# A change to a kernel

A Trainium2 kernel in Tile. Each change is traced through the code before it is run; then its result is given, and at the end why.

## The inputs

From the reference program:

~~~python
D_MODEL = 1024
BATCH = 1
SEQ = 128
DEPTH = 1
DEC_BATCH = 1
DEC_SEQ = 512
PAST_LEN = 128
GRID_W = 64
HEAD_DIM = 64
A_HEADS = 8
A_KV_HEADS = 2
B_HEADS = 8
A_WIDTH = A_HEADS * HEAD_DIM
A_KV_WIDTH = A_KV_HEADS * HEAD_DIM
B_WIDTH = B_HEADS * HEAD_DIM
D_FF = 4 * D_MODEL
WIN_H = 8
WIN_W = 16
Q_BLOCK = 128
ROPE_BASE = 10000.0
ROPE_PAIRS = HEAD_DIM // 4
RMS_EPS = 1e-6
N_MOD = 6
IN_SPLITS = (A_WIDTH, A_KV_WIDTH, A_KV_WIDTH, B_WIDTH, B_WIDTH, B_WIDTH, D_MODEL, D_MODEL)
IN_WIDTH = sum(IN_SPLITS)
SPLIT_POINTS = tuple(int(i) for i in np.cumsum(IN_SPLITS)[:-1])
NEG_INF = -1e30
kernel_name = 'hybrid_dit_gqa_natten_prefix_step'
_drawn_inputs = setup_inputs
def setup_inputs(seed: int = 0) -> dict:
    key = jax.random.key(seed)
    ks = jax.random.split(key, 24)
    nrm = jax.random.normal
    f32 = jnp.float32
    d = D_MODEL
    return {
        'x_prompt': nrm(ks[0], (BATCH, SEQ, d), f32),
        'x_sample': nrm(ks[1], (DEC_BATCH, DEC_SEQ, d), f32),
        'cache_a_k': nrm(ks[2], (DEC_BATCH, DEPTH, PAST_LEN, A_KV_HEADS, HEAD_DIM), f32),
        'cache_a_v': nrm(ks[3], (DEC_BATCH, DEPTH, PAST_LEN, A_KV_HEADS, HEAD_DIM), f32),
        'cache_b_k': nrm(ks[4], (DEC_BATCH, DEPTH, PAST_LEN, B_HEADS, HEAD_DIM), f32),
        'cache_b_v': nrm(ks[5], (DEC_BATCH, DEPTH, PAST_LEN, B_HEADS, HEAD_DIM), f32),
        'c': nrm(ks[6], (DEC_BATCH, d), f32),
        'c_ctx': nrm(ks[7], (d,), f32),
        'w_mod': nrm(ks[8], (DEPTH, d, N_MOD * d), f32) * (0.5 * d ** -0.5),
        'b_mod': nrm(ks[9], (DEPTH, N_MOD * d), f32) * 0.01,
        'norm1_g': 1.0 + 0.01 * nrm(ks[10], (DEPTH, d), f32),
        'norm2_g': 1.0 + 0.01 * nrm(ks[11], (DEPTH, d), f32),
        'w_in': nrm(ks[12], (DEPTH, d, IN_WIDTH), f32) * d ** -0.5,
        'q_norm_g': 1.0 + 0.01 * nrm(ks[13], (DEPTH, HEAD_DIM), f32),
        'k_norm_g': 1.0 + 0.01 * nrm(ks[14], (DEPTH, HEAD_DIM), f32),
        'nat_bias': nrm(ks[15], (DEPTH, B_HEADS, 2 * WIN_H - 1, 2 * WIN_W - 1), f32) * 0.1,
        'w_br_a': nrm(ks[16], (DEPTH, A_WIDTH, d), f32) * A_WIDTH ** -0.5,
        'w_br_b': nrm(ks[17], (DEPTH, B_WIDTH, d), f32) * B_WIDTH ** -0.5,
        'w_out': nrm(ks[18], (DEPTH, d, d), f32) * d ** -0.5,
        'w_mlp_in': nrm(ks[19], (DEPTH, d, D_FF), f32) * d ** -0.5,
        'w_mlp_out': nrm(ks[20], (DEPTH, D_FF, d), f32) * D_FF ** -0.5,
        'final_norm_g': 1.0 + 0.01 * nrm(ks[21], (d,), f32),
    }
def setup_inputs(seed=0):
    import zlib
    import numpy as np
    out = dict(_drawn_inputs(seed))
    spreads = {}
    factors = {'cache_a_k': 8.0,
     'cache_a_v': 8.0,
     'cache_b_k': 5.364,
     'cache_b_v': 4.339,
     'b_mod': 3.775,
     'norm1_g': 6.096,
     'norm2_g': 8.0,
     'q_norm_g': 8.0,
     'k_norm_g': 5.818,
     'nat_bias': 8.0,
     'final_norm_g': 5.519}
    for name, (base, spread) in spreads.items():
        noise = np.random.default_rng([zlib.crc32(name.encode()), seed]).standard_normal(out[name].shape)
        drawn = base * np.exp(spread * noise) if base else spread * noise
        out[name] = __import__('jax').numpy.asarray(drawn.astype(out[name].dtype))
    for name, factor in factors.items():
        out[name] = (out[name] * factor).astype(out[name].dtype)
    return out
~~~

## The kernel

This version passes the check below.

~~~python
import math
from contextlib import ExitStack
import numpy as np
import concourse.bass as bass
import concourse.tile as tile
from concourse import mybir
from concourse._compat import with_exitstack
F32 = mybir.dt.float32
F32R = mybir.dt.float32r
AF = mybir.ActivationFunctionType
OP = mybir.AluOpType
AX = mybir.AxisListType
P = 128
NT = 640
HT = 320
KT = 8
EPS = 1e-6
FIRST = (4, 5, 0)
AFILL = (1, 10, 2, 6, 3, 14)
BFILL = (11, 7, 15, 12, 8, 16, 13, 9, 17)
NR = 9
STEP = 1900
MANUAL = False
NG = 1
NBIAS = 1280
HALVES = (slice(0, HT), slice(HT, NT))
@with_exitstack
def trunk_layer(ctx: ExitStack, tc: tile.TileContext, xT, cT, cRow, wmodA, wmodB, bmod, gains, qkg, tabs, consts,
                cacheK, cacheV, bias, w_in, w_br, w_out, w1, w2, yT, akT, avT, bkT, bvT):
    nc = tc.nc
    PE, ACT, DVE = nc.tensor, nc.scalar, nc.vector
    if MANUAL:
        ctx.enter_context(tc.manual_schedule())
    cst = ctx.enter_context(tc.tile_pool(name="cst", bufs=1))
    sp = ctx.enter_context(tc.tile_pool(name="sp", bufs=1))
    wp = ctx.enter_context(tc.tile_pool(name="wp", bufs=1))
    hp_ = ctx.enter_context(tc.tile_pool(name="hp", bufs=1))
    pp = ctx.enter_context(tc.tile_pool(name="pp", bufs=1, space=bass.MemoryType.PSUM))
    phase = ExitStack()
    ctx.callback(phase.close)
    cur = {}
    def open_phase(name, nu):
        phase.close()
        cur["p"] = phase.enter_context(tc.tile_pool(name=name, bufs=1, reuse_waits="tile"))
        cur["nu"] = nu
        return cur["p"]
    def u(name, dt=F32):
        return cur["p"].tile([P, NT], dt, tag="u", bufs=cur["nu"], name=name)
    def u512(name, dt=F32, bufs=6):
        return cur["p"].tile([P, 512], dt, tag="r", bufs=bufs, name=name)
    def h_pair(name):
        return tuple(hp_.tile([P, NT], F32R, tag="h", bufs=16, name=name + x) for x in "hl")
    def o_tile(name, dt=F32):
        return hp_.tile([P, NT], dt, tag="o", bufs=9, name=name)
    def v_tile(name):
        return cur["p"].tile([P, NT], F32R, tag="v", bufs=26, name=name)
    def small(name, n=2, bufs=24):
        return sp.tile([P, n], F32, tag=f"s{n}", bufs=bufs, name=name)
    def ps_g():
        return pp.tile([P, 512], F32, tag="g", bufs=NG, name="pg")
    def ps_s():
        return pp.tile([P, 2, 512], F32, tag="s", bufs=2, name="pss")
    def ps_t():
        return pp.tile([P, 512], F32, tag="t", bufs=3 - NG, name="pt")
    def ps_o():
        return pp.tile([P, 512], F32, tag="o", bufs=1, name="po")
    def r32(ap):
        return ap.bitcast(F32)
    ACT.preload_act_table_set("natural_log_exp_and_others")
    p0 = open_phase("p0", 13)
    cc = cst.tile([P, KT, 2], F32, name="cc")
    nc.sync.dma_start(cc, cT)
    con = cst.tile([P, 2 * P + 2], F32, name="con")
    nc.sync.dma_start(con, consts)
    ident, blk, sel = con[:, 0:P], con[:, P:2 * P], con[0:4, 2 * P:2 * P + 2]
    gn = cst.tile([P, 3, KT], F32, name="gn")
    nc.sync.dma_start(gn, gains)
    bm = cst.tile([P, 48], F32, name="bm")
    nc.sync.dma_start(bm, bmod)
    qk_g = cst.tile([P, 2], F32, name="qk_g")
    nc.sync.dma_start(qk_g, qkg)
    ones = cst.tile([P, P], F32, name="ones")
    DVE.memset(ones, 1.0 / 1024.0)
    eps = cst.tile([P, 1], F32, name="eps")
    DVE.memset(eps, EPS)
    xs = []
    for f in range(KT):
        x = u(f"x{f}")
        nc.sync.dma_start(x, xT[:, f, :])
        xs.append(x)
    sc_e = cst.tile([P, KT, 2], F32, name="sc_e")
    ACT.activation(sc_e, cc, AF.Exp, scale=-1.0)
    DVE.tensor_scalar(sc_e, sc_e, 1.0, None, op0=OP.add)
    DVE.reciprocal(sc_e, sc_e)
    DVE.tensor_mul(sc_e, sc_e, cc)
    cst4 = cst.tile([P, KT, 4], F32R, name="cst4")
    ACT.activation(cst4[:, :, 0:2], sc_e, AF.Copy)
    DVE.tensor_sub(cst4[:, :, 2:4], sc_e, r32(cst4[:, :, 0:2]))
    b1 = cst.tile([P, 48], F32, name="b1")
    DVE.tensor_scalar(b1, bm, 1.0, None, op0=OP.add)
    def sq_add(acc, x, f, sl):
        if f == 0:
            ACT.activation(acc[:, sl], x[:, sl], AF.Square)
        else:
            q = u("sq")
            ACT.activation(q[:, sl], x[:, sl], AF.Square)
            DVE.tensor_add(acc[:, sl], acc[:, sl], q[:, sl])
    def rstd_half(acc, rstd, h):
        sl = HALVES[h]
        p = ps_t()
        PE.matmul(p[:, :HT], ones, acc[:, sl], start=True, stop=True)
        ACT.activation(rstd[:, sl], p[:, :HT], AF.Ln, bias=eps)
        ACT.activation(rstd[:, sl], rstd[:, sl], AF.Exp, scale=-0.5)
    acc = u("acc")
    rstd = u("rstd")
    for f in range(KT):
        sq_add(acc, xs[f], f, slice(0, NT))
    for h in range(2):
        rstd_half(acc, rstd, h)
    def w_order():
        for n in FIRST + AFILL:
            yield ("in", n), w_in[n]
        for n in BFILL:
            yield ("in", n), w_in[n]
        for n in range(KT):
            for key, src in ((("in", 18 + n), w_in[18 + n]), (("in", 26 + n), w_in[26 + n]), (("br", n), w_br[n])):
                if key[0] == "br" or key[1] not in BFILL:
                    yield key, src
        for n in range(KT):
            yield ("out", n), w_out[n]
        for c in range(4):
            for n in range(KT):
                yield ("w1", 8 * c + n), w1[8 * c + n]
            for n in range(KT):
                yield ("w2", 8 * c + n), w2[c, n]
    class Weights:
        def __init__(self):
            self.order = list(w_order())
            self.pos = {k: i for i, (k, _) in enumerate(self.order)}
            self.st, self.t = {}, {}
            self.nd = self.nc = self.live = 0
        def dma(self):
            if self.nd < len(self.order):
                st = wp.tile([P, KT, P], F32, tag="st", bufs=2, name="wst")
                nc.sync.dma_start(st, self.order[self.nd][1].rearrange("p (k n) -> p k n", k=KT))
                self.st[self.nd] = st
            self.nd += 1
        def conv(self):
            while self.nd <= min(self.nc + 1, len(self.order) - 1):
                self.dma()
            st = self.st.pop(self.nc)
            hi = wp.tile([P, KT, P], F32R, tag="wh", bufs=3, name="wh")
            lo = wp.tile([P, KT, P], F32R, tag="wl", bufs=3, name="wl")
            ACT.activation(hi, st, AF.Copy)
            DVE.tensor_sub(lo, st, r32(hi))
            self.t[self.nc] = (hi, lo)
            self.nc += 1
            self.live += 1
        def get(self, *key):
            i = self.pos[key]
            while self.nc <= i:
                self.conv()
            return self.t.pop(i)
        def done(self):
            self.live -= 1
            self.ahead()
        def ahead(self):
            if self.live < 3 and self.nc < len(self.order):
                self.conv()
    W = Weights()
    def gemm_k(ps, w, x, h, k, xk, first, last):
        wh, wl = w
        xh, xl = x[xk]
        sl = HALVES[h]
        PE.matmul(ps, wh[:, k], xh[:, sl], start=first, stop=False)
        PE.matmul(ps, wh[:, k], xl[:, sl], start=False, stop=False)
        PE.matmul(ps, wl[:, k], xh[:, sl], start=False, stop=last)
    def gemm(ps, w, x, h, ks=range(KT)):
        ks = list(ks)
        for i, k in enumerate(ks):
            gemm_k(ps, w, x, h, k, i if len(ks) < KT else k, i == 0, i == len(ks) - 1)
    def split(dst, src, sl=slice(None)):
        ACT.activation(dst[0][:, sl], src[:, sl], AF.Copy)
        DVE.tensor_sub(dst[1][:, sl], src[:, sl], r32(dst[0][:, sl]))
    SEGS = {0: ((slice(0, P), 0), (slice(P, HT), 1)), 1: ((slice(HT, NT), 1),)}
    def modulate(dst, xn, s, sh, h):
        hf = u("hf")
        for sl, g in SEGS[h]:
            ACT.activation(dst[0][:, sl], xn[:, sl], AF.Identity, scale=s[:, g:g + 1], bias=sh[:, g:g + 1])
            DVE.tensor_scalar(hf[:, sl], xn[:, sl], s[:, g:g + 1], sh[:, g:g + 1], op0=OP.mult, op1=OP.add)
        sl = HALVES[h]
        DVE.tensor_sub(dst[1][:, sl], hf[:, sl], r32(dst[0][:, sl]))
    W0 = [W.get("in", n) for n in FIRST]
    pa, pb = ps_s(), ps_s()
    g0, g1_ = ps_g(), ps_t()
    acc0 = [(pa[:, 0, :HT], pa[:, 1, :HT]), (pb[:, 0, :HT], pb[:, 1, :HT]), (g0[:, :HT], g1_[:, :HT])]
    H1 = []
    for f in range(KT):
        pm = ps_o()
        for q in range(4):
            st = p0.tile([P, 512], F32, tag="ms", bufs=6, name="ms")
            nc.sync.dma_start(st, wmodA[f, :, q * 512:(q + 1) * 512])
            mh = p0.tile([P, 512], F32R, tag="mh", bufs=5, name="mh")
            ml = p0.tile([P, 512], F32R, tag="ml", bufs=5, name="ml")
            ACT.activation(mh, st, AF.Copy)
            DVE.tensor_sub(ml, st, r32(mh))
            for kk in range(2):
                k = 2 * q + kk
                for w in (mh, ml):
                    PE.matmul(pm[0:4, :256], cst4[:, k], w[:, kk * 256:(kk + 1) * 256],
                              start=(k == 0 and w is mh), stop=(k == 7 and w is ml))
        mrow = p0.tile([4, 256], F32, tag="mrow", bufs=2, name="mrow")
        ACT.activation(mrow, pm[0:4, :256], AF.Copy)
        pt = ps_t()
        PE.matmul(pt[:, 0:2], mrow[:, 0:P], sel, start=True, stop=True)
        PE.matmul(pt[:, 2:4], mrow[:, P:2 * P], sel, start=True, stop=True)
        sh, s = small("sh1"), small("sc1")
        DVE.tensor_scalar(sh, pt[:, 0:2], bm[:, f:f + 1], None, op0=OP.add)
        DVE.tensor_scalar(s, pt[:, 2:4], b1[:, 8 + f:9 + f], gn[:, 0, f:f + 1], op0=OP.add, op1=OP.mult)
        xn = u("xn")
        DVE.tensor_mul(xn, xs[f], rstd)
        hp = h_pair(f"h{f}")
        for h in range(2):
            modulate(hp, xn, s, sh, h)
        H1.append(hp)
        for i in range(3):
            for h in range(2):
                gemm_k(acc0[i][h], W0[i], H1, h, f, f, f == 0, f == KT - 1)
    kp = open_phase("attn", 20)
    cos, sin = u512("cos", bufs=NR), u512("sin", bufs=NR)
    nc.sync.dma_start(cos, tabs[0])
    nc.sync.dma_start(sin, tabs[1])
    ck, cv = u("ck"), u("cv")
    nc.sync.dma_start(ck, cacheK)
    nc.sync.dma_start(cv, cacheV)
    SHUF = [(i + 16) % 32 for i in range(32)]
    def r_(name, dt=F32):
        return u512(name, dt, NR)
    def kt_tile(name):
        return kp.tile([P, 896], F32R, tag="k", bufs=8, name=name)
    def qk_norm(raw, g, h):
        sl = HALVES[h]
        sq = r_("qsq")
        ACT.activation(sq[:, :HT], raw[:, sl], AF.Square)
        pt = ps_t()
        PE.matmul(pt[:, :HT], blk, sq[:, :HT], start=True, stop=True)
        rs = r_("qrs")
        ACT.activation(rs[:, :HT], pt[:, :HT], AF.Ln, bias=eps)
        ACT.activation(rs[:, :HT], rs[:, :HT], AF.Exp, scale=-0.5)
        DVE.scalar_tensor_tensor(raw[:, sl], raw[:, sl], g, rs[:, :HT], op0=OP.mult, op1=OP.mult)
    def rope(raw):
        lat = raw[:, P:NT]
        rot, t = r_("rot"), r_("rt")
        DVE.stream_shuffle(rot, lat, SHUF)
        DVE.tensor_mul(rot, rot, sin)
        DVE.tensor_mul(t, lat, cos)
        DVE.tensor_add(lat, t, rot)
    def half(e):
        return slice(64 * e, 64 * e + 64)
    def q_part(qs, e, sl, src):
        ACT.activation(qs[half(e), sl], src[half(e)], AF.Copy, scale=0.125)
        DVE.scalar_tensor_tensor(qs[half(1 - e), sl], src[half(e)], 0.125, r32(qs[half(e), sl]),
                                 op0=OP.mult, op1=OP.subtract)
    def k_part(k, e, dst, src):
        s = src[half(e)]
        ACT.activation(k[0][half(e), dst], s, AF.Copy)
        DVE.tensor_sub(k[1][half(e), dst], s, r32(k[0][half(e), dst]))
    def k_dup(k, e, n):
        for t in k:
            nc.sync.dma_start(r32(t[half(1 - e), :n]), r32(t[half(e), :n]))
    def v_cols(v, t0, n):
        vv = v[:, t0 * 256:(t0 + n) * 256].rearrange("p (a b) -> p a b", b=P)
        return vv[:, :, 0:64], vv[:, :, 64:P]
    def v_stack(raw, cvp):
        v = kp.tile([P, 6 * 256], F32R, tag="V", bufs=2, name="vst")
        for t0, n in ((5, 1), (0, 4), (4, 1)):
            if t0 == 5:
                s = cvp
            else:
                s = ps_t()
                for j in range(n):
                    PE.transpose(s[:, j * P:(j + 1) * P], raw[:, (t0 + j) * P:(t0 + j + 1) * P], ident)
                s = s[:, :n * P]
            s = s.rearrange("p (a d) -> p a d", d=64)
            vh, vl = v_cols(v, t0, n)
            ACT.activation(vh, s, AF.Copy)
            DVE.tensor_sub(vl, s, r32(vh))
        return lambda t, e: v[:, t * 256 + e * P:t * 256 + (e + 1) * P]
    def p_split(pt, n):
        ph, pl = r_("ph", F32R), r_("pl", F32R)
        ACT.activation(ph[:, :n], pt[:, :n], AF.Copy)
        DVE.tensor_sub(pl[:, :n], pt[:, :n], r32(ph[:, :n]))
        return ph, pl
    def combine(dst, ps, n):
        t = r_("ct")
        ACT.activation(t[0:64, :n], ps[64:P], AF.Copy)
        DVE.tensor_add(dst, ps[0:64], t[0:64, :n])
    def normalise(p, sm):
        rc = small("rc", 1)
        DVE.reciprocal(rc, sm)
        DVE.tensor_scalar(p, p, rc, None, op0=OP.mult)
    class HeadA:
        nS, nT = 4, 5
        def __init__(self, hd):
            self.j, self.e, self.g = hd // 2, hd % 2, hd // 4
            self.need = ("aq", self.j)
        def S(self, qt):
            if qt == 0:
                self.p = []
            q = AQ[self.j][self.e][:, P + qt * P:P + (qt + 1) * P]
            kh, kl = AK[self.g]
            ps = ps_s()
            for j in range(2):
                c = slice(P + j * HT, P + (j + 1) * HT)
                PE.matmul(ps[:, j, :HT], q, kh[:, c], start=True, stop=False)
                PE.matmul(ps[:, j, :HT], q, kl[:, c], start=False, stop=True)
            p = u("pa")
            nm, sm = small("nm", 1), small("sm", 1)
            DVE.tensor_reduce(nm, ps[:, :, :HT], axis=AX.XY, op=OP.max, negate=True)
            ACT.activation(p.rearrange("p (a b) -> p a b", a=2), ps[:, :, :HT], AF.Exp, bias=nm, accum_out=sm)
            normalise(p, sm)
            self.p.append(p)
            return 540
        def T(self, t):
            pt = ps_t()
            for qt in range(4):
                PE.transpose(pt[:, qt * P:(qt + 1) * P], self.p[qt][:, t * P:(t + 1) * P], ident)
            ph, pl = p_split(pt, 512)
            def pv():
                if t == 0:
                    self.po = ps_o()
                v = AV(t + 1, self.g)
                PE.matmul(self.po, v, ph, start=(t == 0), stop=False)
                PE.matmul(self.po, v, pl, start=False, stop=(t == 4))
                if t == 4:
                    combine(AO[self.j][half(self.e), P:NT], self.po, 512)
                return 430
            return 250, pv
    BQ = ((P, 384, 1, 256), (P, 512, 0, 0), (384, 512, 0, 128), (512, 384, 1, 0))
    BL = (0, 0, 1, 2)
    BG = (((4, 0, 4),), ((0, 0, 2), (3, 2, 4)), ((1, 0, 3),), ((2, 1, 4),))
    class HeadB:
        nS, nT = 4, 4
        def __init__(self, hd):
            self.hd, self.j, self.e = hd, hd // 2, hd % 2
            self.need = ("b", self.j)
        def S(self, qt):
            if qt == 0:
                self.p = []
                self.bt = [u("bt") for _ in range(2)]
                for i in range(2):
                    nc.sync.dma_start(self.bt[i], bias[self.hd, :, i * NT:(i + 1) * NT])
            if qt % 2 == 0:
                self.ps = ps_s()
            ps = self.ps[:, qt % 2]
            kh, kl = BK[self.j][self.e]
            c0, w, bi, b0 = BQ[qt]
            q = BQS[self.j][self.e][:, P + qt * P:P + (qt + 1) * P]
            PE.matmul(ps[:, :w], q, kh[:, c0:c0 + w], start=True, stop=False)
            PE.matmul(ps[:, :w], q, kl[:, c0:c0 + w], start=False, stop=True)
            p = u("pb")
            mx, nm, sm = small("mx", 1), small("nm", 1), small("sm", 1)
            DVE.tensor_tensor_reduce(ps[:, :w], ps[:, :w], self.bt[bi][:, b0:b0 + w], 1.0, -3.0e38,
                                     OP.add, OP.max, accum_out=mx)
            DVE.tensor_scalar(nm, mx, -1.0, None, op0=OP.mult)
            ACT.activation(p[:, :w], ps[:, :w], AF.Exp, bias=nm, accum_out=sm)
            normalise(p[:, :w], sm)
            self.p.append(p)
            return 380
        def T(self, gi):
            pt = ps_t()
            c = 0
            for t, q0, q1 in BG[gi]:
                for qt in range(q0, q1):
                    k = (0, 0, 384, 256)[qt] if t == 4 else (P if qt < 2 else 0) + (t - BL[qt]) * P
                    PE.transpose(pt[:, c:c + P], self.p[qt][:, k:k + P], ident)
                    c += P
            ph, pl = p_split(pt, c)
            def pv():
                if gi == 0:
                    self.po = ps_o()
                c = 0
                for t, q0, q1 in BG[gi]:
                    n = (q1 - q0) * P
                    v = BV[self.j](5 if t == 4 else t + 1, self.e)
                    PE.matmul(self.po[:, q0 * P:q1 * P], v, ph[:, c:c + n], start=(gi == 0), stop=False)
                    PE.matmul(self.po[:, q0 * P:q1 * P], v, pl[:, c:c + n], start=False, stop=(gi == 3))
                    c += n
                if gi == 3:
                    combine(BO[self.j][half(self.e), P:NT], self.po, 512)
                return 400
            return 230, pv
    class CtxPair:
        nS, nT = 1, 1
        def __init__(self, mixer, j):
            self.mixer, self.j = mixer, j
            self.need = ("aq" if mixer == "a" else "b", j)
        def S(self, _):
            j = self.j
            if self.mixer == "a":
                qs, ks = AQ[j], (AK[j // 2],) * 2
            else:
                qs, ks = BQS[j], BK[j]
            ps = ps_s()
            for e in range(2):
                for i in range(2):
                    PE.matmul(ps[:, e, 0:256], qs[e][:, 0:P], ks[e][i][:, 0:256], start=(i == 0), stop=(i == 1))
            self.p = p = r_("pc")
            nm, sm, rc = small("cm"), small("cs"), small("cr")
            DVE.tensor_reduce(nm, ps[:, :, 0:P], axis=AX.X, op=OP.max, negate=True)
            for e in range(2):
                ACT.activation(p[:, e * P:(e + 1) * P], ps[:, e, 0:P], AF.Exp, bias=nm[:, e:e + 1],
                               accum_out=sm[:, e:e + 1])
            DVE.reciprocal(rc, sm)
            for e in range(2):
                DVE.tensor_scalar(p[:, e * P:(e + 1) * P], p[:, e * P:(e + 1) * P], rc[:, e:e + 1], None, op0=OP.mult)
            return 430
        def T(self, _):
            pt = ps_t()
            for e in range(2):
                PE.transpose(pt[:, e * P:(e + 1) * P], self.p[:, e * P:(e + 1) * P], ident)
            ph, pl = p_split(pt, 256)
            def pv():
                for e in range(1 if self.mixer == "a" else 2):
                    v, o = (AV(0, self.j // 2), AO) if self.mixer == "a" else (BV[self.j](0, e), BO)
                    po = ps_o()
                    PE.matmul(po[:, :256], v, ph[:, :256], start=True, stop=False)
                    PE.matmul(po[:, :256], v, pl[:, :256], start=False, stop=True)
                    for e2 in (0, 1) if self.mixer == "a" else (e,):
                        combine(o[self.j][half(e2), 0:P], po[:, e2 * P:(e2 + 1) * P], P)
                return 430
            return 110, pv
    AQ, BQS, BK, BV = {}, {}, {}, {}
    AO = [None] * 4
    BO = [None] * 4
    ready = set()
    def a_q_post(j, raw):
        for h in range(2):
            qk_norm(raw, qk_g[:, 0:1], h)
        rope(raw)
        AQ[j] = [u("qs", F32R) for _ in range(2)]
        for e in range(2):
            q_part(AQ[j][e], e, slice(0, NT), raw)
        ready.add(("aq", j))
    raws = []
    for i in range(3):
        raw = u("raw")
        for h in range(2):
            if h:
                DVE.tensor_copy(raw[:, HALVES[h]], acc0[i][h])
            else:
                ACT.activation(raw[:, HALVES[h]], acc0[i][h], AF.Copy)
        raws.append(raw)
    for _ in range(3):
        W.done()
    for h in range(2):
        qk_norm(raws[0], qk_g[:, 1:2], h)
    nc.sync.dma_start(akT, raws[0][:, 0:P])
    rope(raws[0])
    AK = []
    for e in range(2):
        k = (kt_tile("akh"), kt_tile("akl"))
        k_part(k, e, slice(NT, NT + P), ck[:, 0:P])
        k_part(k, e, slice(0, NT), raws[0])
        k_dup(k, e, NT + P)
        AK.append(k)
    a_q_post(0, raws[2])
    nc.sync.dma_start(avT, raws[1][:, 0:P])
    AV = v_stack(raws[1], cv[:, 0:P])
    def fill_tile(n):
        w = W.get("in", n)
        kind, j = ("aq", n) if n < 4 else ("bq", n - 6) if n < 10 else ("bk", n - 10) if n < 14 else ("bv", n - 14)
        raw = qs = ks = None
        for h in range(2):
            sl = HALVES[h]
            pg = ps_g()
            ps = pg[:, :HT]
            for k in range(KT):
                gemm_k(ps, w, H1, h, k, k, k == 0, k == KT - 1)
                yield 400
            if h == 1:
                W.done()
            if kind == "bq":
                if h == 0:
                    qs = [u("qs", F32R) for _ in range(2)]
                for e in range(2):
                    q_part(qs[e], e, sl, ps)
            else:
                if h == 0:
                    raw = u("raw")
                ACT.activation(raw[:, sl], ps, AF.Copy)
        if kind == "aq":
            a_q_post(j, raw)
        elif kind == "bq":
            BQS[j] = qs
        elif kind == "bk":
            nc.sync.dma_start(bkT[j], raw[:, 0:P])
            ckj = ck[:, (j + 1) * P:(j + 2) * P]
            BK[j] = []
            for e in range(2):
                k = (kt_tile("bkh"), kt_tile("bkl"))
                k_part(k, e, slice(P, 2 * P), ckj)
                k_part(k, e, slice(6 * P, 7 * P), ckj)
                k_part(k, e, slice(0, P), raw[:, 0:P])
                k_part(k, e, slice(2 * P, 6 * P), raw[:, P:NT])
                k_dup(k, e, 7 * P)
                BK[j].append(k)
        else:
            nc.sync.dma_start(bvT[j], raw[:, 0:P])
            BV[j] = v_stack(raw, cv[:, (j + 1) * P:(j + 2) * P])
            ready.add(("b", j))
    class Filler:
        def __init__(self):
            self.todo = list(AFILL + BFILL)
            self.allowed = len(AFILL)
            self.cur = None
            self.debt = 0
        def step(self):
            while True:
                if self.cur is None:
                    if not self.todo or not self.allowed:
                        return None
                    self.allowed -= 1
                    self.cur = fill_tile(self.todo.pop(0))
                c = next(self.cur, None)
                if c is not None:
                    return c
                self.cur = None
        def spend(self, ns):
            self.debt += ns
            while self.debt > 0:
                c = self.step()
                if c is None:
                    self.debt = 0
                    return
                self.debt -= c
        def until(self, what):
            while what not in ready and self.step() is not None:
                pass
            assert what in ready, what
    F = Filler()
    def attention(units):
        prev = pend = None
        for cur_u in units + [None]:
            if cur_u is not None:
                F.until(cur_u.need)
                if AO[cur_u.j] is None and not isinstance(cur_u, HeadB) and getattr(cur_u, "mixer", "a") == "a":
                    AO[cur_u.j] = o_tile(f"ao{cur_u.j}")
                elif isinstance(cur_u, HeadB) and BO[cur_u.j] is None:
                    BO[cur_u.j] = o_tile(f"bo{cur_u.j}")
                    F.allowed += 3
            steps = max(cur_u.nS if cur_u else 0, prev.nT if prev else 0)
            for i in range(steps):
                t, new = 0, None
                if prev is not None and i < prev.nT:
                    c, new = prev.T(i)
                    t += c
                if cur_u is not None and i < cur_u.nS:
                    t += cur_u.S(i)
                if pend is not None:
                    t += pend()
                pend = new
                F.spend(max(0, STEP - t))
            prev = cur_u
        if pend is not None:
            pend()
    units = []
    for j in range(4):
        units += [HeadA(2 * j), HeadA(2 * j + 1), CtxPair("a", j)]
    for j in range(4):
        units += [HeadB(2 * j), HeadB(2 * j + 1), CtxPair("b", j)]
    attention(units)
    mp = open_phase("late", 9)
    mods = cst.tile([P, 32, 2], F32, name="mods")
    def late_mods():
        cb = mp.tile([P, 2, 1024], F32, name="cb")
        for i in range(2):
            nc.sync.dma_start(cb[:, i], bass.AP(tensor=cRow.tensor, offset=cRow.offset + i * 1024,
                                                ap=[[0, P], [1, 1024]]))
            for q in range(2):
                c = cb[:, i, q * 512:(q + 1) * 512]
                t = mp.tile([P, 512], F32, tag="mt", bufs=1, name="cbt")
                ACT.activation(t, c, AF.Exp, scale=-1.0)
                ACT.activation(t, t, AF.Ln, bias=1.0)
                ACT.activation(t, t, AF.Exp, scale=-1.0)
                DVE.tensor_mul(c, c, t)
        for n in range(32):
            part = small("mp", 4, 4)
            for q in range(2):
                st = mp.tile([P, 512], F32, tag="ms", bufs=2, name="wmt")
                nc.sync.dma_start(st, wmodB[n, :, q * 512:(q + 1) * 512])
                for i in range(2):
                    t = mp.tile([P, 512], F32, tag="mt", bufs=1, name="mt")
                    DVE.scalar_tensor_tensor(t, st, 1.0, cb[:, i, q * 512:(q + 1) * 512], op0=OP.mult, op1=OP.mult,
                                             accum_out=part[:, 2 * q + i:2 * q + i + 1])
            DVE.tensor_add(mods[:, n], part[:, 0:2], part[:, 2:4])
            if 16 <= n < 24:
                DVE.tensor_scalar(mods[:, n], mods[:, n], b1[:, 16 + n:17 + n], gn[:, 1, n - 16:n - 15],
                                  op0=OP.add, op1=OP.mult)
            else:
                DVE.tensor_scalar(mods[:, n], mods[:, n], bm[:, 16 + n:17 + n], None, op0=OP.add)
            yield
    lm = late_mods()
    def mod(chunk, f):
        return mods[:, 8 * chunk + f]
    def sigmoid(ps):
        s = u("sg")
        ACT.activation(s[:, :HT], ps, AF.Exp, scale=-1.0)
        ACT.activation(s[:, :HT], s[:, :HT], AF.Ln, bias=1.0)
        ACT.activation(s[:, :HT], s[:, :HT], AF.Exp, scale=-1.0)
        return s
    class Units:
        n = 0
        def ps(self):
            self.n += 1
            if self.n % 3:
                if self.n % 3 == 1:
                    self.s = ps_s()
                return self.s[:, self.n % 3 - 1, :HT]
            return ps_g()[:, :HT]
    un = Units()
    AOS, BOS = [], []
    for j in range(4):
        for src, dst in ((AO[j], AOS), (BO[j], BOS)):
            d = (v_tile("osh"), o_tile("osl", F32R))
            split(d, src)
            dst.append(d)
    M = []
    for n in range(KT):
        wa, wb, wr = W.get("in", 18 + n), W.get("in", 26 + n), W.get("br", n)
        m = (v_tile("mh"), v_tile("ml"))
        sg = {}
        for i, w in enumerate((wa, wb)):
            for h in range(2):
                ps = un.ps()
                gemm(ps, w, H1, h)
                sg[i, h] = sigmoid(ps)
            W.done()
        for h in range(2):
            sl = HALVES[h]
            for i, src in enumerate((AOS, BOS)):
                ps = un.ps()
                gemm(ps, wr, src, h, range(4 * i, 4 * i + 4))
                DVE.tensor_mul(sg[i, h][:, :HT], ps, sg[i, h][:, :HT])
            DVE.tensor_add(sg[0, h][:, :HT], sg[0, h][:, :HT], sg[1, h][:, :HT])
            ACT.activation(m[0][:, sl], sg[0, h][:, :HT], AF.Copy)
            DVE.tensor_sub(m[1][:, sl], sg[0, h][:, :HT], r32(m[0][:, sl]))
        W.done()
        M.append(m)
        for _ in range(3):
            next(lm)
    def order(n, tail):
        a = [(i, h) for i in range(n - tail) for h in range(2)]
        return a + [(i, h) for h in range(2) for i in range(n - tail, n)]
    X1 = {}
    acc2 = u("acc2")
    Wt = {}
    for n, h in order(KT, 3):
        if n not in Wt:
            Wt[n] = W.get("out", n)
            X1[n] = o_tile(f"x1_{n}")
            nc.sync.dma_start(X1[n], xT[:, n, :])
        ps = un.ps()
        gemm(ps, Wt[n], M, h)
        if h:
            W.done()
        off = HALVES[h].start
        for sl, g in SEGS[h]:
            DVE.scalar_tensor_tensor(X1[n][:, sl], ps[:, sl.start - off:sl.stop - off], mod(0, n)[:, g:g + 1],
                                     X1[n][:, sl], op0=OP.mult, op1=OP.add)
        sq_add(acc2, X1[n], n, HALVES[h])
    rstd2 = u("rstd2")
    H2 = [h_pair(f"hh{f}") for f in range(KT)]
    for h in range(2):
        rstd_half(acc2, rstd2, h)
        for f in range(KT):
            xn = u("xn2")
            DVE.tensor_mul(xn[:, HALVES[h]], X1[f][:, HALVES[h]], rstd2[:, HALVES[h]])
            modulate(H2[f], xn, mod(2, f), mod(1, f), h)
    acc3 = u("acc3")
    for c in range(4):
        hid = [(v_tile("hidh"), v_tile("hidl")) for _ in range(KT)]
        Wt = {}
        units = [(i, h) for i in range(KT) for h in range(2)]
        if c == 0:
            units = [(i, h) for h in range(2) for i in range(3)] + units[6:]
        for n, h in units:
            if n not in Wt:
                Wt[n] = W.get("w1", 8 * c + n)
            ps = un.ps()
            gemm(ps, Wt[n], H2, h)
            if h:
                W.done()
            sl = HALVES[h]
            r = u("rl")
            ACT.activation(r[:, :HT], ps, AF.Relu)
            ACT.activation(hid[n][0][:, sl], r[:, :HT], AF.Square)
            DVE.tensor_mul(r[:, :HT], r[:, :HT], r[:, :HT])
            DVE.tensor_sub(hid[n][1][:, sl], r[:, :HT], r32(hid[n][0][:, sl]))
            if c == 0 and h == 0:
                next(lm)
        Wt = {}
        for n, h in order(KT, 3 if c == 3 else 0):
            if n not in Wt:
                Wt[n] = W.get("w2", 8 * c + n)
            ps = un.ps()
            gemm(ps, Wt[n], hid, h)
            if h:
                W.done()
            off = HALVES[h].start
            for sl, g in SEGS[h]:
                DVE.scalar_tensor_tensor(X1[n][:, sl], ps[:, sl.start - off:sl.stop - off], mod(3, n)[:, g:g + 1],
                                         X1[n][:, sl], op0=OP.mult, op1=OP.add)
            if c == 3:
                sq_add(acc3, X1[n], n, HALVES[h])
    rstd3 = u("rstd3")
    for h in range(2):
        rstd_half(acc3, rstd3, h)
        for f in range(KT):
            sl = HALVES[h]
            y = u("y")
            DVE.scalar_tensor_tensor(y[:, sl], X1[f][:, sl], gn[:, 2, f:f + 1], rstd3[:, sl], op0=OP.mult, op1=OP.mult)
            nc.sync.dma_start(yT[:, f, sl], y[:, sl])
def _tiles(w, n0, n1):
    K = w.shape[0]
    w = w[:, n0:n1].reshape(K // P, P, (n1 - n0) // P, P)
    return np.ascontiguousarray(w.transpose(2, 1, 0, 3)).reshape((n1 - n0) // P, P, K)
def _rope_tables():
    t = np.arange(512)
    col, row = t // 8, t % 8
    inv = (10000.0 ** (-np.arange(16, dtype=np.float64) / 16))
    ang = np.zeros((P, 512))
    sgn = np.zeros((P, 1))
    for p in range(P):
        d = p % 64
        ang[p] = (row if d < 32 else col) * inv[d % 16]
        sgn[p] = -1.0 if d % 32 < 16 else 1.0
    return np.stack([np.cos(ang), np.sin(ang) * sgn]).astype(np.float32)
def _bias_index():
    MASK, ZERO = 15 * 31, 15 * 31 + 1
    def block(qc0, kc0, kcn):
        q, k = np.arange(P)[:, None], np.arange(kcn * 8)[None, :]
        cq, rq = qc0 + q // 8, q % 8
        ck, rk = kc0 + k // 8, k % 8
        cs = np.clip(cq - 8, 0, 48)
        ok = (ck >= cs) & (ck < cs + 16)
        idx = (rk - rq + 7) * 31 + np.clip(ck - cq + 15, 0, 30)
        return np.where(ok, idx, MASK)
    z = np.full((P, P), ZERO)
    return np.concatenate([z, block(16, 0, 48), z, block(48, 32, 32), z, block(0, 0, 32)], axis=1)
def _host(i):
    a = {k: np.asarray(v) for k, v in i.items()}
    f = np.float32
    x = np.concatenate([a["x_prompt"][0], a["x_sample"][0].reshape(8, 64, 1024).transpose(1, 0, 2).reshape(512, 1024)])
    feat = lambda t: np.ascontiguousarray(t.T.reshape(KT, P, -1).transpose(1, 0, 2))
    cvec = np.stack([a["c_ctx"], a["c"][0]])
    wm = a["w_mod"][0]
    sh = _tiles(wm, 0, 1024).reshape(8, P, 8, P)
    sc = _tiles(wm, 1024, 2048).reshape(8, P, 8, P)
    wmodA = np.concatenate([sh, sc], axis=3).reshape(8, P, 2048)
    wmodB = np.ascontiguousarray(wm[:, 2048:].T).reshape(32, P, 1024)
    col = lambda v: np.ascontiguousarray(v.reshape(-1, P).T)
    gains = np.stack([col(a["norm1_g"][0]), col(a["norm2_g"][0]), col(a["final_norm_g"])], axis=1)
    qkg = np.stack([np.tile(a["q_norm_g"][0], 2), np.tile(a["k_norm_g"][0], 2)], axis=1)
    con = np.zeros((P, 2 * P + 2), f)
    con[:, 0:P] = np.eye(P)
    con[0:64, P:P + 64] = 1.0 / 64
    con[64:P, P + 64:2 * P] = 1.0 / 64
    for r in range(4):
        con[r, 2 * P + r % 2] = 1.0
    keys = np.concatenate([a["cache_a_k"][0, 0].reshape(P, P), a["cache_b_k"][0, 0].reshape(P, 512)], axis=1)
    cacheK = np.ascontiguousarray(keys.T.reshape(5, P, P).transpose(1, 0, 2)).reshape(P, NT)
    cacheV = np.concatenate([a["cache_a_v"][0, 0].reshape(P, P), a["cache_b_v"][0, 0].reshape(P, 512)], axis=1)
    nb = a["nat_bias"][0].reshape(8, 15 * 31)
    nb = np.concatenate([nb, np.tile(np.array([[-1e30, 0.0]], f), (8, 1))], axis=1)
    bias = nb[:, _bias_index()]
    wbr = np.concatenate([_tiles(a["w_br_a"][0], 0, 1024), _tiles(a["w_br_b"][0], 0, 1024)], axis=2)
    w2 = a["w_mlp_out"][0].reshape(4, 1024, 1024)
    arrays = dict(
        xT=feat(x), cT=feat(cvec), cRow=cvec, wmodA=wmodA, wmodB=wmodB, bmod=col(a["b_mod"][0]), gains=gains, qkg=qkg,
        tabs=_rope_tables(), consts=con, cacheK=cacheK, cacheV=cacheV, bias=bias,
        w_in=_tiles(a["w_in"][0], 0, 4352), w_br=wbr, w_out=_tiles(a["w_out"][0], 0, 1024),
        w1=_tiles(a["w_mlp_in"][0], 0, 4096), w2=np.stack([_tiles(w2[c], 0, 1024) for c in range(4)]),
    )
    return {k: np.ascontiguousarray(v) for k, v in arrays.items()}
_OUTS = dict(yT=(P, KT, NT), akT=(P, P), avT=(P, P), bkT=(4, P, P), bvT=(4, P, P))
def kernel(**inputs):
    import concourse.bacc as _bacc
    from concourse.bass_utils import run_bass_kernel_spmd as _run
    nc = _bacc.Bacc("TRN2", target_bir_lowering=False, num_devices=1)
    arrays = _host(inputs)
    args = [nc.dram_tensor(k, v.shape, mybir.dt.from_np(v.dtype), kind="ExternalInput").ap() for k, v in arrays.items()]
    args += [nc.dram_tensor(k, s, F32, kind="ExternalOutput").ap() for k, s in _OUTS.items()]
    with tile.TileContext(nc) as tc:
        trunk_layer(tc, *args)
    r = _run(nc, [arrays], core_ids=[0])
    o = {k: np.asarray(r.results[0][k]) for k in _OUTS}
    y = o["yT"].transpose(2, 1, 0).reshape(NT, 1024)
    yp = np.ascontiguousarray(y[:P])[None]
    ys = np.ascontiguousarray(y[P:].reshape(64, 8, 1024).transpose(1, 0, 2)).reshape(1, 512, 1024)
    ak = np.ascontiguousarray(o["akT"].T).reshape(1, 1, P, 2, 64)
    av = np.ascontiguousarray(o["avT"].T).reshape(1, 1, P, 2, 64)
    bk = np.ascontiguousarray(o["bkT"].transpose(2, 0, 1)).reshape(1, 1, P, 8, 64)
    bv = np.ascontiguousarray(o["bvT"].transpose(2, 0, 1)).reshape(1, 1, P, 8, 64)
    return yp, ys, ak, av, bk, bv
~~~

## The check

Each version is built for the chip and then run in the instruction-level simulator with its race detector on. The run must end, and the outputs must be finite and agree with the reference within bounds. A version can fail by a data race, a semaphore race, a deadlock, NaN or inf, wrong values, a read of memory that it has not written, or a refusal by the build. The simulator fills memory that was never written with NaN and refuses most reads of bytes that still belong to an earlier tile. Tile gives a tile its slot at its first write; tiles of one tag take their slots in the order in which the code first writes them, while other ready work may be reordered; a deadlock over slots is found when the kernel is built.

## Change 1, to the kernel above

~~~diff
--- before.py
+++ after.py
@@ -19,9 +19,9 @@
 AFILL = (1, 10, 2, 6, 3, 14)
 BFILL = (11, 7, 15, 12, 8, 16, 13, 9, 17)
 NR = 9
-STEP = 1900
+STEP = 1300
 MANUAL = False
-NG = 1
+NG = 2
 NBIAS = 1280
 HALVES = (slice(0, HT), slice(HT, NT))
 @with_exitstack
~~~

### Trace

1. The diff has one hunk with two edits. `STEP = 1300` (was 1900) is the per-step budget in `F.spend(max(0, STEP - t))`, so it alters how many filler matmul pieces are issued between attention steps. `NG = 2` (was 1) alters two PSUM tags: `ps_g` has `bufs=NG`, so tag "g" goes from 1 to 2 slots, and `ps_t` has `bufs=3 - NG`, so tag "t" goes from 2 slots to 1. No shape, index or semaphore is named.

2. PSUM space. "g" is 2 tiles of [P, 512] fp32, 2 KiB each, so 2 banks. "s" is 2 tiles of [P, 2, 512], 4 KiB each, so 4 banks. "t" is 1 bank and "o" is 1 bank. The sum is 2 + 4 + 1 + 1 = 8, and the Trainium skill's PSUM page gives 8 banks of 2 KiB per partition. Before, it was 1 + 4 + 2 + 1 = 8. The space closes exactly.

3. Users of tag "t" up to the first matmul group. `rstd_half` writes `p = ps_t()` twice, for h = 0 and h = 1. Each is read by `ACT.activation(rstd[:, sl], p[:, :HT], AF.Ln, bias=eps)` and is then dead. With one slot, the second tile waits for the first Ln. That Ln depends only on its own matmul, so this merely serialises.

4. The next statement using the tag is `g0, g1_ = ps_g(), ps_t()`. `g1_` is not a scratch tile: it is `acc0[2][1]`, the second-half accumulator of the third weight of FIRST (`("in", 0)`). Its writers are `gemm_k(acc0[i][h], W0[i], H1, h, f, f, f == 0, f == KT - 1)` with i = 2, h = 1, over f = 0..7. Its reader is `DVE.tensor_copy(raw[:, HALVES[h]], acc0[i][h])` in the `raws` loop, after the whole f loop. Question: does anything else need a "t" slot while it lives?

5. Trip f = 0. `pt = ps_t()` is first written by `PE.matmul(pt[:, 0:2], mrow[:, 0:P], sel, start=True, stop=True)`. It is read by the two `DVE.tensor_scalar` lines making `sh` and `s`, and the slot is freed. Then `modulate` builds h0, and the gemm with i = 2, h = 1 performs the first write of `g1_`, which takes the single slot of "t". The slot is not taken at the `tile()` call, so f = 0 passes.

6. Trip f = 1. A new `pt = ps_t()` has its first write in the same matmul line. The only slot belongs to `g1_`, which can be released only after its last accessor, the `tensor_copy`. That copy needs the f = 7 matmul into `g1_`. Before it comes the f = 1 matmul, whose operand is `H1[1]`, written by `modulate(hp, xn, s, sh, h)`, whose `s` and `sh` come from this very `pt`. The chain is: pt(1) waits for release of `g1_`, release waits for gemm f = 1..7, and gemm f = 1 waits for h1, which waits for pt(1). This is a cycle.

7. Could reordering break it? First writes of one tag follow code order: pt(0), `g1_`, pt(1), up to pt(7). Letting pt(1) go ahead of `g1_` is therefore not available, and pt(2) to pt(7) would need the same. If the slot were taken at the call instead, pt(0) would already block. Under the old value the tag had two slots: `g1_` held one and the pt tiles rotated through the other.

8. Does the extra "g" slot help? `ps_g` and `ps_t` are different tags in `pp`; the added bank serves only tag "g", where `g0` uses one and the other is idle in this phase. It cannot be lent to `pt`.

9. Remaining places. Smaller `STEP` only lessens filler between steps; `F.until(cur_u.need)` still forces each needed projection and asserts it. In attention, `pt` in `T` is consumed by `p_split` before another `ps_t()`, and `v_stack` and `qk_norm` likewise read each tile soon after writing, so one slot there would only serialise.

10. Weighing. The single certain fault is the slot cycle at f = 1 of the first modulation loop, independent of timing and of `STEP`. It is met when slots are assigned, before any value is computed. The forecast is that the build finds a deadlock over tag "t".

Verdict before the run: it deadlocks (chance of passing: 2 in 100).

### Result

The version deadlocked.

~~~text
DeadlockException: Deadlock detected!
Tile wh_849 (needed by I-851, InstActivation from kernel.py::154) is waiting for a slot of tag 'wh' (without tag= or offset=, a tile's tag is its name) of pool 'wp' (bufs=3); all of that tag's slots are held by wh_150, wh_156, wh_162.
Tile pt_295 (needed by I-296, InstMatmult from kernel.py::215) is waiting for a slot of tag 't' of pool 'pp' (bufs=1); all of that tag's slots are held by pt_169.
Tile po_498 (needed by I-505, InstMatmult from kernel.py::210) is waiting for a slot of tag 'o' of pool 'pp' (bufs=1); all of that tag's slots are held by po_416.
Tile mrow_457 (needed by I-458, InstActivation from kernel.py::213) is waiting for a slot of tag 'mrow' (without tag= or offset=, a tile's tag is its name) of pool 'p0' (bufs=2); all of that tag's slots are held by mrow_293, mrow_375.
Tile mh_593 (needed by I-595, InstActivation from kernel.py::205) is waiting for a slot of tag 'mh' (without tag= or offset=, a tile's tag is its name) of pool 'p0' (bufs=5); all of that tag's slots are held by mh_501, mh_511, mh_521, mh_531, mh_583.
Tile ms_693 (needed by I-694, InstDMACopy from kernel.py::202) is waiting for a slot of tag 'ms' (without tag= or offset=, a tile's tag is its name) of pool 'p0' (bufs=6); all of that tag's slots are held by ms_591, ms_601, ms_611, ms_663, ms_673, ms_683.
Tile wst_853 (needed by I-854, InstDMACopy from kernel.py::145) is waiting for a slot of tag 'st' of pool 'wp' (bufs=2); all of that tag's slots are held by wst_160, wst_847.
If the tiles on a line above must be live at the same time, raise bufs= for their tag or give some of them another tag.
  line 794, in kernel: with tile.TileContext(nc) as tc:
~~~

## Trying a fix

Step 6 found this fault: pt_295 is the f = 1 tile of its cycle, and pt_169, holding the only slot of 't' (bufs=1), is its `g1_`. The wh, mrow, mh, ms and wst lines are backlog. The long-lived accumulator belongs in tag "g", whose second slot `NG = 2` supplies.

~~~diff
--- before.py
+++ after.py
@@ -193,5 +193,5 @@
     W0 = [W.get("in", n) for n in FIRST]
     pa, pb = ps_s(), ps_s()
-    g0, g1_ = ps_g(), ps_t()
+    g0, g1_ = ps_g(), ps_g()
     acc0 = [(pa[:, 0, :HT], pa[:, 1, :HT]), (pb[:, 0, :HT], pb[:, 1, :HT]), (g0[:, :HT], g1_[:, :HT])]
     H1 = []
~~~

Both accumulators now fill the two "g" slots until the `raws` copies, and each pt rotates through the one "t" slot after its readers. PSUM stays at 8 banks. The new risk is that `fill_tile` needs "g", but its first write comes after those copies. A smaller `STEP` postpones filler; `F.until` still completes each needed set within `allowed`, and fewer filler results are live early. Every later `ps_t` tile is read before the next, so a pass is likely. Chance of passing: 91 in 100.

The patched version passed the check.

The run confirms that one "t" slot is enough once `g1_` lives in "g". The check passed with both edits, `STEP = 1300` and `NG = 2`, in force; the patched version was not run on a chip. The patch cures the fault and gives up no part of the change. In the first phase neither "g" slot is spare, and with one "t" slot each `pt` still waits for the readers of the one before. No other place needs mending.

## Why change 1 failed

The rule that decides the case is that a tile takes its slot at its first write, in code order within a tag, as the check's description says, and that the slot comes free only after the tile's last accessor. Before the change `3 - NG` gave tag "t" two slots: the accumulator kept one through all eight trips, and the scratch tiles took turns in the other.

On a chip. The build stops while the instructions are being ordered, so no program exists and nothing reaches a chip.

The trace in hindsight. The forecast was right, and step 6 decided it. The numbering agrees: po_416 and po_498 are 82 apart, so counting back gives po_252 and mrow_293 for f = 1, and pt_295 follows mrow_293. Step 5's first write at f = 0 fits pt_169 being the holder. Step 2's count of 8 banks, 2 + 4 + 1 + 1, holds for the patched version too. Step 8 points at the way out: the idle "g" slot cannot be lent to `pt`, but it can hold `g1_`. Step 9's claim that the smaller `STEP` and one "t" slot do no harm in attention was untested when the build stopped; the patched version keeps both and passes.

To carry over. When a change lowers the number of slots of a tag, list every tile of that tag whose last use depends on a later tile of the same tag, such as an accumulator that stays live across a loop, and check that a slot remains for those later tiles.
